# MLP down projection: the chain of Winograd weight sums is shared between Pool and the Vector engine, with the Vector quarter loops reordered to match

A Trainium2 kernel in raw Bass, reviewed for correctness before it was run.

## The reference

~~~python
import numpy as np
import jax
import jax.numpy as jnp
from jax import lax
D_MODEL = 1024
BATCH = 1
SEQ = 512
DEPTH = 2
EPS = 1e-6
ROPE_THETA = 10000.0
NEG = -1e30
TINY = 1e-30
Q_BLOCK = 128
NSA_HEADS = 8
NSA_KV_GROUPS = 2
NSA_HEAD_DIM = 64
CMP_BLOCK = 32
CMP_STRIDE = 16
CMP_HIDDEN = 4 * NSA_HEAD_DIM
SLC_BLOCK = 64
SLC_TOPK = 16
N_LOCAL_FORCED = 2
FORCE_BONUS = 1e4
SLC_Q_BLOCK = 64
WINDOW = 512
MLA_HEADS = 8
MLA_Q_LORA = 256
MLA_KV_LORA = 128
MLA_NOPE = 64
MLA_ROPE = 32
MLA_V = 64
D_FF = 4 * D_MODEL
NSA_Q_COLS = NSA_HEADS * NSA_HEAD_DIM
NSA_KV_COLS = 2 * NSA_KV_GROUPS * NSA_HEAD_DIM
NSA_GATE_COLS = 3 * NSA_HEADS
IN_SPLITS = (NSA_Q_COLS, NSA_KV_COLS, NSA_KV_COLS, NSA_KV_COLS, NSA_GATE_COLS,
             MLA_Q_LORA, MLA_KV_LORA, MLA_ROPE, D_MODEL, D_MODEL)
IN_COLS = sum(IN_SPLITS)
kernel_name = 'hybrid_nsa_mla_gated_block'
def rms_norm(x, g):
    xf = x.astype(jnp.float32)
    y = xf * lax.rsqrt(jnp.mean(xf * xf, axis=-1, keepdims=True) + EPS)
    return (y * g.astype(jnp.float32)).astype(x.dtype)
def rope(x, pos):
    d = x.shape[-1]
    inv = ROPE_THETA ** (-jnp.arange(0, d, 2, dtype=jnp.float32) / d)
    ang = pos.astype(jnp.float32)[:, None] * inv[None, :]
    cos, sin = jnp.cos(ang), jnp.sin(ang)
    x1, x2 = jnp.split(x.astype(jnp.float32), 2, axis=-1)
    out = jnp.concatenate([x1 * cos - x2 * sin, x1 * sin + x2 * cos], axis=-1)
    return out.astype(x.dtype)
def masked_softmax(s, mask):
    sf = jnp.where(mask, s.astype(jnp.float32), NEG)
    m = jnp.max(sf, axis=-1, keepdims=True)
    e = jnp.where(mask, jnp.exp(sf - m), 0.0)
    p = e / jnp.maximum(jnp.sum(e, axis=-1, keepdims=True), TINY)
    return p.astype(s.dtype)
def split_cols(t):
    offsets = np.cumsum(np.array(IN_SPLITS))[:-1].tolist()
    return jnp.split(t, offsets, axis=-1)
def overlap_matrix(n_cmp, n_slc):
    start = np.arange(n_cmp) * CMP_STRIDE
    sel = np.arange(n_slc) * SLC_BLOCK
    lo = np.maximum(start[:, None], sel[None, :])
    hi = np.minimum(start[:, None] + CMP_BLOCK, sel[None, :] + SLC_BLOCK)
    return (np.clip(hi - lo, 0, None) / CMP_BLOCK).astype(np.float32)
_gather_bg = jax.vmap(jax.vmap(lambda t, i: t[i]))
def nsa_attention(q_flat, kv_cmp, kv_slc, kv_win, gate_logits, cmp_pe, cmp_w1, cmp_w2, pos):
    B, S, _ = q_flat.shape
    G, R, hd = NSA_KV_GROUPS, NSA_HEADS // NSA_KV_GROUPS, NSA_HEAD_DIM
    scale = hd ** -0.5
    q = rope(q_flat.reshape(B, S, G, R, hd).transpose(0, 2, 3, 1, 4), pos)
    def split_kv(kv):
        a = kv.reshape(B, S, 2, G, hd).transpose(2, 0, 3, 1, 4)
        return rope(a[0], pos), a[1]
    k_c, v_c = split_kv(kv_cmp)
    k_s, v_s = split_kv(kv_slc)
    k_w, v_w = split_kv(kv_win)
    n_cmp = (S - CMP_BLOCK) // CMP_STRIDE + 1
    blk_idx = jnp.arange(n_cmp)[:, None] * CMP_STRIDE + jnp.arange(CMP_BLOCK)[None, :]
    def compress(t, j):
        tb = t[:, :, blk_idx] + cmp_pe[j]
        h = jax.nn.silu(tb.reshape(B, G, n_cmp, CMP_BLOCK * hd) @ cmp_w1[j])
        return h @ cmp_w2[j]
    kc = compress(k_c, 0)
    vc = compress(v_c, 1)
    cmp_end = jnp.arange(n_cmp) * CMP_STRIDE + CMP_BLOCK - 1
    cmp_mask = cmp_end[None, :] <= pos[:, None]
    s_cmp = jnp.einsum('bgrsd,bgnd->bgrsn', q, kc) * scale
    p_cmp = masked_softmax(s_cmp, cmp_mask)
    o_cmp = jnp.einsum('bgrsn,bgnd->bgrsd', p_cmp, vc)
    n_slc = S // SLC_BLOCK
    k_top = min(SLC_TOPK, n_slc)
    ov = jnp.asarray(overlap_matrix(n_cmp, n_slc))
    imp = jnp.einsum('bgrsn,nj->bgsj', p_cmp.astype(jnp.float32), ov)
    blk = jnp.arange(n_slc)[None, :]
    cur = (pos // SLC_BLOCK)[:, None]
    causal = blk <= cur
    forced = (blk == 0) | ((cur - blk >= 0) & (cur - blk < N_LOCAL_FORCED))
    score = jnp.where(causal, imp + jnp.where(forced, FORCE_BONUS, 0.0), NEG)
    vals, sel_idx = lax.top_k(score, k_top)
    sel_ok = vals > 0.5 * NEG
    QS = SLC_Q_BLOCK
    nq = S // QS
    qc = jnp.moveaxis(q.reshape(B, G, R, nq, QS, hd), 3, 0)
    ic = jnp.moveaxis(sel_idx.reshape(B, G, nq, QS, k_top), 2, 0)
    okc = jnp.moveaxis(sel_ok.reshape(B, G, nq, QS, k_top), 2, 0)
    pc = pos.reshape(nq, QS)
    def slc_block(args):
        qb, ib, okb, tb = args
        tok = (ib[..., None] * SLC_BLOCK + jnp.arange(SLC_BLOCK)).reshape(
            ib.shape[:-1] + (ib.shape[-1] * SLC_BLOCK,))
        kg = _gather_bg(k_s, tok)
        vg = _gather_bg(v_s, tok)
        mask = jnp.repeat(okb, SLC_BLOCK, axis=-1) & (tok <= tb[:, None])
        s = jnp.einsum('bgrqd,bgqtd->bgrqt', qb, kg) * scale
        p = masked_softmax(s, mask[:, :, None])
        return jnp.einsum('bgrqt,bgqtd->bgrqd', p, vg)
    o_slc = lax.map(slc_block, (qc, ic, okc, pc))
    o_slc = jnp.moveaxis(o_slc, 0, 3).reshape(B, G, R, S, hd)
    nb = S // Q_BLOCK
    pad = ((0, 0), (0, 0), (WINDOW, 0), (0, 0))
    band = jnp.arange(nb)[:, None] * Q_BLOCK + jnp.arange(Q_BLOCK + WINDOW)[None, :]
    kband = jnp.moveaxis(jnp.pad(k_w, pad)[:, :, band], 2, 0)
    vband = jnp.moveaxis(jnp.pad(v_w, pad)[:, :, band], 2, 0)
    kpos = band - WINDOW
    qw = jnp.moveaxis(q.reshape(B, G, R, nb, Q_BLOCK, hd), 3, 0)
    pw = pos.reshape(nb, Q_BLOCK)
    def win_block(args):
        qb, kb, vb, tq, tk = args
        diff = tq[:, None] - tk[None, :]
        mask = (tk[None, :] >= 0) & (diff >= 0) & (diff < WINDOW)
        s = jnp.einsum('bgrqd,bgkd->bgrqk', qb, kb) * scale
        p = masked_softmax(s, mask)
        return jnp.einsum('bgrqk,bgkd->bgrqd', p, vb)
    o_win = lax.map(win_block, (qw, kband, vband, pw, kpos))
    o_win = jnp.moveaxis(o_win, 0, 3).reshape(B, G, R, S, hd)
    g = jax.nn.sigmoid(gate_logits).reshape(B, S, 3, G, R).transpose(2, 0, 3, 4, 1)[..., None]
    o = g[0] * o_cmp + g[1] * o_slc + g[2] * o_win
    return o.transpose(0, 3, 1, 2, 4).reshape(B, S, NSA_HEADS * hd)
def mla_attention(cq, ckv, k_rope_raw, q_norm, kv_norm, w_uq, w_ukv, pos):
    B, S, _ = cq.shape
    H = MLA_HEADS
    dq = MLA_NOPE + MLA_ROPE
    q = (rms_norm(cq, q_norm) @ w_uq).reshape(B, S, H, dq).transpose(0, 2, 1, 3)
    q = jnp.concatenate([q[..., :MLA_NOPE], rope(q[..., MLA_NOPE:], pos)], axis=-1)
    kv = (rms_norm(ckv, kv_norm) @ w_ukv).reshape(B, S, H, MLA_NOPE + MLA_V).transpose(0, 2, 1, 3)
    k_nope, v = kv[..., :MLA_NOPE], kv[..., MLA_NOPE:]
    k_pe = rope(k_rope_raw[:, None], pos)
    k = jnp.concatenate([k_nope, jnp.broadcast_to(k_pe, (B, H, S, MLA_ROPE))], axis=-1)
    scale = dq ** -0.5
    nb = S // Q_BLOCK
    qc = jnp.moveaxis(q.reshape(B, H, nb, Q_BLOCK, dq), 2, 0)
    pc = pos.reshape(nb, Q_BLOCK)
    def blk(args):
        qb, tq = args
        s = jnp.einsum('bhqd,bhkd->bhqk', qb, k) * scale
        p = masked_softmax(s, tq[:, None] >= pos[None, :])
        return jnp.einsum('bhqk,bhkd->bhqd', p, v)
    o = jnp.moveaxis(lax.map(blk, (qc, pc)), 0, 2).reshape(B, H, S, MLA_V)
    return o.transpose(0, 2, 1, 3).reshape(B, S, H * MLA_V)
def setup_inputs(seed: int = 0) -> dict:
    key = jax.random.key(seed)
    ks = jax.random.split(key, 20)
    L = DEPTH
    hd = NSA_HEAD_DIM
    def nrm(k, shape, scale):
        return jax.random.normal(k, shape, jnp.float32) * scale
    def gain(k, shape):
        return 1.0 + nrm(k, shape, 0.02)
    return {
        'x': nrm(ks[0], (BATCH, SEQ, D_MODEL), 1.0),
        'attn_norm': gain(ks[1], (L, D_MODEL)),
        'w_in': nrm(ks[2], (L, D_MODEL, IN_COLS), D_MODEL ** -0.5),
        'cmp_pe': nrm(ks[3], (L, 2, CMP_BLOCK, hd), 0.1),
        'cmp_w1': nrm(ks[4], (L, 2, CMP_BLOCK * hd, CMP_HIDDEN), (CMP_BLOCK * hd) ** -0.5),
        'cmp_w2': nrm(ks[5], (L, 2, CMP_HIDDEN, hd), CMP_HIDDEN ** -0.5),
        'nsa_w_o': nrm(ks[6], (L, NSA_Q_COLS, D_MODEL), NSA_Q_COLS ** -0.5),
        'mla_q_norm': gain(ks[7], (L, MLA_Q_LORA)),
        'mla_kv_norm': gain(ks[8], (L, MLA_KV_LORA)),
        'mla_w_uq': nrm(ks[9], (L, MLA_Q_LORA, MLA_HEADS * (MLA_NOPE + MLA_ROPE)), MLA_Q_LORA ** -0.5),
        'mla_w_ukv': nrm(ks[10], (L, MLA_KV_LORA, MLA_HEADS * (MLA_NOPE + MLA_V)), MLA_KV_LORA ** -0.5),
        'mla_w_o': nrm(ks[11], (L, MLA_HEADS * MLA_V, D_MODEL), (MLA_HEADS * MLA_V) ** -0.5),
        'w_out': nrm(ks[12], (L, D_MODEL, D_MODEL), D_MODEL ** -0.5),
        'mlp_norm': gain(ks[13], (L, D_MODEL)),
        'w_up': nrm(ks[14], (L, D_MODEL, D_FF), D_MODEL ** -0.5),
        'w_down': nrm(ks[15], (L, D_FF, D_MODEL), D_FF ** -0.5),
        'final_norm': gain(ks[16], (D_MODEL,)),
    }
def reference(x, attn_norm, w_in, cmp_pe, cmp_w1, cmp_w2, nsa_w_o, mla_q_norm, mla_kv_norm,
              mla_w_uq, mla_w_ukv, mla_w_o, w_out, mlp_norm, w_up, w_down, final_norm):
    S = x.shape[1]
    pos = jnp.arange(S, dtype=jnp.int32)
    for l in range(DEPTH):
        xn = rms_norm(x, attn_norm[l])
        (nsa_q, kv_c, kv_s, kv_w, nsa_g, cq, ckv, k_rope_raw,
         gate_a, gate_b) = split_cols(xn @ w_in[l])
        o_a = nsa_attention(nsa_q, kv_c, kv_s, kv_w, nsa_g, cmp_pe[l], cmp_w1[l], cmp_w2[l], pos)
        o_b = mla_attention(cq, ckv, k_rope_raw, mla_q_norm[l], mla_kv_norm[l],
                            mla_w_uq[l], mla_w_ukv[l], pos)
        merged = (jax.nn.sigmoid(gate_a) * (o_a @ nsa_w_o[l])
                  + jax.nn.sigmoid(gate_b) * (o_b @ mla_w_o[l]))
        x = x + merged @ w_out[l]
        hn = rms_norm(x, mlp_norm[l])
        x = x + jnp.square(jax.nn.relu(hn @ w_up[l])) @ w_down[l]
    return rms_norm(x, final_norm)
_drawn_inputs = setup_inputs
def setup_inputs(seed=0):
    import zlib
    import numpy as np
    out = dict(_drawn_inputs(seed))
    spreads = {}
    factors = {'attn_norm': 8.0,
     'cmp_pe': 2.711,
     'mla_q_norm': 8.0,
     'mla_kv_norm': 8.0,
     'final_norm': 2.846}
    for name, (base, spread) in spreads.items():
        noise = np.random.default_rng([zlib.crc32(name.encode()), seed]).standard_normal(out[name].shape)
        drawn = base * np.exp(spread * noise) if base else spread * noise
        out[name] = jnp.asarray(drawn.astype(out[name].dtype))
    for name, factor in factors.items():
        out[name] = (out[name] * factor).astype(out[name].dtype)
    return out
~~~

## The kernel before

This version passed the check below.

Parts that the change does not touch are left out, as marked.

~~~python
from contextlib import ExitStack
import concourse.bass as bass
from concourse import mybir
F32 = mybir.dt.float32
R32 = mybir.dt.float32r
BF16 = mybir.dt.bfloat16
ACT = mybir.ActivationFunctionType
ALU = mybir.AluOpType
AX = mybir.AxisListType
P = 128
L = 2
S = 512
D = 1024
KT = D // P
QT = S // P
HD = 64
HEADS = 8
PAIRS = HEADS // 2
N_CMP = (S - 32) // 16 + 1
NC = 32
EPS = 1e-6
TINY = 1e-30
NSA_SCALE = HD ** -0.5
MLA_SCALE = 96 ** -0.5
NGATE = 2 * KT
PREFIX = [("KC", 0), ("VC", 0), ("KS", 0), ("V", 0), ("KW", 0), ("V", 1), ("Q", 0), ("CQ", 0), ("Q", 1), ("CQ", 1),
          ("W1", 0), ("CQ", 2), ("W1", 1), ("Q", 2), ("W1", 2), ("MISC", 0), ("W1", 3), ("Q", 3), ("W1", 4), ("GATE", 0),
          ("GATE", 1), ("W1", 5), ("W2K", 0), ("GATE", 2), ("W1", 6), ("GATE", 3), ("W1", 7), ("GATE", 4), ("W2V", 0)]
FIRST_GATE, EARLY = 5, 13
DURING = [("GATE", i) for i in range(FIRST_GATE, EARLY)] + [("MLA", 0)] + [("GATE", i) for i in range(EARLY, NGATE)]
LATE = [("MLA", 1), ("MLA", 2), ("WA", 0), ("MLA", 3), ("WA", 1), ("WA", 2), ("WA", 3)]
UNITS = PREFIX + DURING + LATE
UNIT = {item: u for u, item in enumerate(UNITS)}
U_WB = len(UNITS)
U_OUT = U_WB + KT // 2
U_MLP = U_OUT + KT
QUARTERS = 4
U_QUARTER = 2 * KT
NU = U_MLP + QUARTERS * U_QUARTER
SMALL_UNITS = ("W1", "W2K", "W2V")
SMALL = [u for u, item in enumerate(UNITS) if item[0] in SMALL_UNITS]
BIG = [u for u in range(NU) if u not in SMALL]
SN = {u: n for n, u in enumerate(SMALL)}
BN = {u: b for b, u in enumerate(BIG)}
NS, NB = len(SMALL), len(BIG)
BN.update({NU + b: NB + b for b in range(2)})
SMALL_AT = {("CQ", 1): [1], ("CQ", 2): [2], ("Q", 2): [3], ("MISC", 0): [4], ("Q", 3): [5],
# ... lines 48 to 53 left out
NSA_JOBS = [(t, e, br, qt) for t in range(PAIRS) for e in range(2) for br in range(2) for qt in reversed(range(QT))]
MLA_JOBS = [(t, e, 0, qt) for t in range(PAIRS) for e in range(2) for qt in reversed(range(QT))]
JOBS = NSA_JOBS + MLA_JOBS
NJ, NSA_NJ = len(JOBS), len(NSA_JOBS)
NHP = NJ // QT
NHEAD = 2 * HEADS
PT_STEP = 384
PT_LEN = 3 * PT_STEP + S
LAG_SUM, LAG_T, LAG_SPLIT, LAG_PV, LAG_O = 2, 4, 5, 7, 8
STEPS = NJ + LAG_O + 2
LATE_AT = {STEPS - 5: [0, 2], STEPS - 4: [1, 3], STEPS - 3: [4, 5]}
LATE_ROW = {m: j + 1 for m, j in ((2, NJ - 5), (3, NJ - 4), (4, NJ - 3), (5, NJ - 1))}
PROB_ROWS = [0, 1, 2, 3, 6]
PIECES = 4
FIRST_STEPS = [0, 0, 1, 1, 2, 3, 4, 5, 6, 7, 8, 9]
FILL = {i: [] for i in range(STEPS)}
FILL[10].append((("WT", 0), 0))
FILL[12].append((("WT", 1), 0))
for n in range(len(DURING) * PIECES):
    at = FIRST_STEPS[n] if n < 3 * PIECES else 11 + (n - 3 * PIECES) * 4 // 3
    FILL[at].append((DURING[n // PIECES], n % PIECES))
for item, steps in ((("MLA", 1), (65, 66, 67, 71)), (("MLA", 2), (73, 74, 75, 78)), (("WA", 0), (76, 77, 79, 80)),
                    (("MLA", 3), (81, 82, 83, 86)), (("WA", 1), (84, 85, 87, 88)), (("WA", 2), (90, 91, 93, 94)),
# ... lines 77 to 79 left out
FIRST_STEP = {item: min(i for i in FILL if (item, 0) in FILL[i]) for item in DURING + LATE}
LAST_STEP = {item: max(i for i in FILL if any(item == x for x, _ in FILL[i])) for item in DURING + LATE}
SPLIT_STEP = {}
# ... lines 83 to 85 left out
KEY_STEP = {(0, 0): FIRST_STEP["MLA", 0] + 5, (0, 1): FIRST_STEP["MLA", 0] + 8,
            (1, 0): FIRST_STEP["MLA", 1] + 2, (1, 1): FIRST_STEP["MLA", 1] + 5}
VECTOR_RESTS = [UNIT["MLA", 3]]
# ... lines 89 to 97 left out
FIRST_TILES = [("KC", 0), ("VC", 0), ("KS", 0), ("KW", 0), ("Q", 0), ("CQ", 0), ("Q", 1), ("CQ", 1), ("CQ", 2), ("CM", 0),
               ("Q", 2), ("MISC", 0), ("CB", 0), ("CB", 1), ("GT", 0), ("Q", 3), ("HT", 0), ("GATE", 0), ("GATE", 1),
               ("W2K", 0), ("GATE", 2), ("CS", 0), ("GATE", 3), ("CS", 1), ("GATE", 4), ("HT", 1), ("W2V", 0)]
ENDED = [(i, tile_of(*piece)) for i in range(STEPS) for piece in FILL[i] if ends(*piece)]
TILES = FIRST_TILES + [t for _, t in ENDED]
TILE = {t: g for g, t in enumerate(TILES)}
G_OUT = len(TILES)
G_MLP = G_OUT + KT
NG = G_MLP + QUARTERS * U_QUARTER
GFREE0 = KT + 4
EMPTY = {}
for i, t in ENDED:
    EMPTY[t] = max([i + 1] + list(EMPTY.values()))
EMPTY_AT = {i: [t for t in EMPTY if EMPTY[t] == i] for i in range(-2, STEPS + 1)}
BANK = {t: g % 4 for g, t in enumerate(FIRST_TILES)}
# ... lines 113 to 117 left out
LAST_BANKS = [0, 1, 4, 5]
BANKS = [BANK[t] for t in TILES] + [LAST_BANKS[n % 4] for n in range(NG - G_OUT)]
BEFORE = [max([h for h in range(g) if BANKS[h] == BANKS[g]],
              default=max([-len(LAST_BANKS)] + [h - NG for h in range(NG) if BANKS[h] == BANKS[g]])) for g in range(NG)]
LAST_T = [max(g for g, t in enumerate(FIRST_TILES) if BANK[t] == 2 + i) for i in range(2)]
ROPED = [("KC", 0), ("KS", 0), ("KW", 0), ("Q", 0), ("Q", 1), ("Q", 2), ("Q", 3)]
PR_ATTN, PR_MLP, PR_QN, PR_KVN, PR_PE, NPAR = 0, 8, 16, 18, 19, 51
QK_AFTER = [NSA_NJ // 2, NSA_NJ, NSA_NJ + 8, NSA_NJ + 16]
V_AFTER = [8, NSA_NJ // QT, NSA_NJ // QT + 2, NSA_NJ // QT + 4]
MHI, MLO = {}, {}
# ... lines 128 to 139 left out
NMHI, NMLO = len(MHI), len(MLO)
AREA = 10240
SUPERS = KT // 2
HALF = S // 2
A11, A12, A22, S1, S2, S3, S4 = range(7)
B11, B22, B21, T1, T2, T3, T4 = range(7)
PRODUCTS = [(A11, B11, 2, 0), (S2, T2, 2, 1), (S1, T1, 3, 0), (S3, T3, 3, 1), (A12, B21, 0, 1), (S4, B22, 0, 0),
# ... lines 147 to 158 left out
def build(nc, units, units_n, params, x_in, tables, cf32, cmasks, gates_dram, out):
    ctx = ExitStack()
    with ctx:
        def sb(name, shape, dt):
            return ctx.enter_context(nc.sbuf_tensor(name, shape, dt))
        def bank(name):
            return ctx.enter_context(nc.psum_tensor(name, [P, 512], F32))
        def sem(name):
            return ctx.enter_context(nc.semaphore(name))
        x = sb("x", [P, KT, S], F32)
        stage = sb("stage", [P, 2, 1024], F32)
        wsplit = sb("wsplit", [P, 2, 2, 1024], R32)
        xg = sb("xg", [P, 2, KT, S], R32)
        with nc.sbuf_tensor("halves", [P, 2, SUPERS, 7, HALF], R32) as halves:
            with nc.sbuf_tensor("dsplit", [P, 2, 2, 7, 2, P], R32) as dsplit:
                with nc.sbuf_tensor("wsum", [P, 4, 2 * P], F32) as wsum0:
                    with nc.sbuf_tensor("upair", [P, 2, HALF], F32) as upair:
# ... lines 176 to 178 left out
        with nc.sbuf_tensor("csq", [P, 3, S], F32) as csq:
            pass
        pcT = sb("pcT", [P, 2, 2, S], R32)
        with nc.sbuf_tensor("narrow", [P, 2, 2, 1024], R32) as narrow:
            with nc.sbuf_tensor("stage_n", [P, 2, 1024], F32) as stage_n:
# ... lines 184 to 187 left out
        F = sb("F", [P, 8, S], F32)
        E = sb("E", [P, 6, S], F32)
        Y = sb("Y", [P, 2, S], F32)
# ... lines 191 to 206 left out
        QS = area[:, 0:4096].rearrange("p (h n) -> p h n", h=HEADS)
        KN = area[:, 4096:8192].rearrange("p (g b c n) -> p b g c n", b=2, g=2, c=2)
        VN = area[:, 8192:10240].rearrange("p (t b g n) -> p t b g n", t=QT, b=2, g=2)
        MQ = area[:, 0:4096].rearrange("p (s e c n) -> p s e c n", s=2, e=2, c=2)
        MK = area[:, 4096:8192].rearrange("p (s e c n) -> p s e c n", s=2, e=2, c=2)
        MV = [pcT[:, 0, :, :].rearrange("p c n -> p (c n)").rearrange("p (t e n) -> p t e n", t=QT, e=2),
              area[:, 8192:9216].rearrange("p (t e n) -> p t e n", t=QT, e=2)]
        H = area[:, 0:8192].rearrange("p (c m n) -> p c m n", c=2, m=KT)
        PT = area_b[:, :].rearrange("p (s c n) -> p s c n", s=2, c=2)
        TB = area_b[:, 0:4096].rearrange("p (k j c n) -> p k j c n", k=2, j=16, c=2)
        HK = area_b[:, 4096:4352].rearrange("p (c j n) -> p c j n", c=2, j=2)
        kcmp = area_b[:, S + PT_STEP:S + PT_STEP + 4 * NC].rearrange("p (c n) -> p c n", c=2)
        HV = area_b[:, 4352:5376].rearrange("p (c j g n) -> p c j g n", c=2, j=2, g=2)
# ... lines 220 to 223 left out
        cosR, sinR = Y[:, 0, :], Y[:, 1, :]
        wsum = [wsum0[:, :, :], E[:, 4:6, :].rearrange("p a (b n) -> p (a b) n", b=2)]
        mixed = [F[:, 4:8, :].rearrange("p a (b n) -> p (a b) n", b=2), E[:, 0:4, :].rearrange("p a (b n) -> p (a b) n", b=2)]
        U2, U3, U4, U1 = upair[:, 0, :], upair[:, 1, :], kpe[:, 0:HALF], kpe[:, HALF:S]
        G = [bank("G0"), bank("G1")]
        SB = [bank("S0"), bank("S1")]
        TP = [bank("T0"), bank("T1")]
        O = [bank("O0"), bank("O1")]
        PS = G + TP + O
        SETS = [[G[0], G[1], O[0], O[1]], [SB[0], SB[1], TP[0], TP[1]]]
# ... lines 234 to 245 left out
        def staged(u):
            return stage_n[:, SN[u] % 2, :] if u in SN else stage[:, BN[u] % 2, :]
        def split_begins(eng, l, u, f=0):
            if u in SN:
# ... lines 250 to 253 left out
        def down_landed(eng, l, k, f):
            b = BN[U_MLP + KT + k]
            eng.wait_ge(s_w[b % 2], l * (8 * NB) + f * (16 * KT) + (b // 2 + 1) * 16)
        def down_slot(k):
            return BN[U_MLP + KT + k] % 2
        def split_rounded(eng, l, u, f=0):
# ... lines 260 to 326 left out
        s_gst = sems("s_gst0", "s_gst1")
        s_ald = sems("s_ald0", "s_ald1")
        s_gld = sems("s_gld0", "s_gld1", "s_gld2", "s_gld3", "s_gld4", "s_gld5")
        s_hcp, s_hsum, s_ht, s_hs = sems("s_hcp", "s_hsum", "s_ht", "s_hs")
        s_hT, s_hThi = sems("s_hT", "s_hThi")
        s_kchi = sem("s_kchi")
        s_cs, s_cmax, s_cexp, s_cw = sems("s_cs", "s_cmax", "s_cexp", "s_cw")
        s_cT, s_cThi = sems("s_cT", "s_cThi")
        s_scores, s_max, s_exp, s_rsum, s_scl = sems("s_scores", "s_max", "s_exp", "s_rsum", "s_scl")
        s_trans, s_phi, s_plo = sems("s_trans", "s_phi", "s_plo")
        s_pv = sem("s_pv")
        s_ohi, s_ofree, s_olo = sems("s_ohi", "s_ofree", "s_olo")
        s_mready, s_mhi, s_mlo = sems("s_mready", "s_mhi", "s_mlo")
        s_mab, s_mg, s_mghi, s_mglo = sems("s_mab", "s_mg", "s_mghi", "s_mglo")
        s_hsq, s_hmix, s_hpart, s_hhi, s_hlo = sems("s_hsq", "s_hmix", "s_hpart", "s_hhi", "s_hlo")
        s_mixpart, s_sumpart, s_wsum, s_dhi = sems("s_mixpart", "s_sumpart", "s_wsum", "s_dhi")
        s_prod, s_u1, s_u2, s_u, s_xp = sems("s_prod", "s_u1", "s_u2", "s_u", "s_xp")
        s_xs, s_turned, s_fina, s_find = sems("s_xs", "s_turned", "s_fina", "s_find")
        s_out, s_outp = sems("s_out", "s_outp")
        s_stand = sem("s_stand")
        s_carry = sem("s_carry")
        s_dvec = sem("s_dvec")
        block = ctx.enter_context(nc.Block())
        @block.sync
        def _(sp):
            def load(n, eng_slot):
                sp.dma_start(stage[:, eng_slot, :], units[bass.ds(n, 1)].rearrange("o p n -> (o p) n")).then_inc(s_w[eng_slot], 16)
            def load_narrow(n, slot):
                sp.dma_start(stage_n[:, slot, :], units_n[bass.ds(n, 1)].rearrange("o p n -> (o p) n")).then_inc(s_wn[slot], 16)
            sp.dma_start(par_all[:, :], params).then_inc(s_params, 16)
            sp.dma_start(stage[:, 0, 0:512], units[0][:, 0:512]).then_inc(s_wfirst, 16)
            sp.dma_start(stage[:, 0, 512:1024], units[0][:, 512:1024]).then_inc(s_w[0], 16)
            for i in range(1, 4):
                sp.dma_start(x[:, 2 * i:2 * i + 2, :], x_in[:, 2 * i:2 * i + 2, :]).then_inc(s_x[i + 1], 16)
            sp.dma_start(stage[:, 1, :], units[1]).then_inc(s_w[1], 16)
            for l in range(L):
                for u in range(U_MLP):
# ... lines 364 to 390 left out
        def _(pool):
# ... lines 392 to 398 left out
            for l in range(L):
                def key_rest(br):
                    pool.wait_ge(s_rhi, l * 6 + (br + 1))
                    for gr in range(2):
                        src = F[64 * gr:64 * gr + 64, 4 + (br + 1) % 2, :]
                        for hf in range(2):
                            ins = pool.tensor_tensor(KN[64 * hf:64 * hf + 64, br, gr, 1, :], src,
                                                     KN[64 * gr:64 * gr + 64, br, gr, 0, :], ALU.subtract)
                    ins.then_inc(s_kl, 1)
                def scale(j):
# ... lines 409 to 414 left out
                def split_lo(u):
                    split_rounded(pool, l, u)
                    pool.tensor_tensor(wslot(u)[:, 1, :], staged(u), wslot(u)[:, 0, :], ALU.subtract)\
                        .then_inc(s_wlo[BN[u] % 2], 1)
                def store_gate(i):
# ... lines 420 to 422 left out
                def output_rest(n, scaled):
                    half_ = slice(64 * (n % 2), 64 * (n % 2) + 64)
                    pool.wait_ge(s_scl, l * NJ + scaled)
                    pool.wait_ge(s_ofree, l * NHEAD + (n + 1))
                    pool.tensor_tensor(o_place(n, 1), F[half_, 5, :], F[half_, 4, :], ALU.add)\
                        .then_inc(s_olo, 1)
                    pool.wait_ge(s_olo, l * NHEAD + (n + 1))
# ... lines 430 to 433 left out
                def mla_key_rest(p, e, scaled):
# ... lines 435 to 437 left out
                    pool.wait_ge(s_mhi, l * NMHI + (MHI["PE", p, e] + 1))
                    pool.tensor_tensor(MK[64:128, p, e, 1, :], kpe[64:128, :], MK[64:128, p, e, 0, :], ALU.subtract)\
                        .then_inc(s_mlo, 1)
                    pool.wait_ge(s_mlo, l * NMLO + (MLO["PE", p, e] + 1))
                def mla_query_rest(p, e):
                    pool.wait_ge(s_mhi, l * NMHI + (MHI["MQ", p, e] + 1))
                    pool.tensor_tensor(MQ[:, p % 2, e, 1, :], E[:, e, :], MQ[:, p % 2, e, 0, :], ALU.subtract)\
                        .then_inc(s_mlo, 1)
                def load_gate(m):
# ... lines 447 to 467 left out
                pool.wait_ge(s_csq, l * 3 + 2)
                pool.tensor_tensor(csq[:, 0, :], csq[:, 0, :], csq[:, 1, :], ALU.add).then_inc(s_csum, 1)
                for i in range(FIRST_GATE):
                    store_gate(i)
# ... lines 472 to 503 left out
                def full_square(f, m):
                    p = m // 2
                    pool.wait_ge(s_gfree, l * NG + f * U_QUARTER + (G_MLP + m + 1 + GFREE0))
                    if p >= 2:
                        pool.wait_ge(s_hlo, l * (QUARTERS * SUPERS) + f * SUPERS + (p - 1))
                    y = Y[:, m % 2, :].rearrange("p (b n) -> p b n", b=2)
                    pool.tensor_tensor(mixed[p % 2][:, 2 * (m % 2):2 * (m % 2) + 2, :], y, y, ALU.mult).then_inc(s_hsq, 1)
                def mixtures(f, p):
                    b = mixed[p % 2]
                    b12, b11, b22, b21, t1, t2, t3, t4 = (b[:, i, :] for i in range(8))
                    pool.wait_ge(s_hsq, l * (QUARTERS * KT) + f * KT + (2 * p + 2))
                    pool.tensor_tensor(t1, b12, b11, ALU.subtract).then_inc(s_mixpart, 1)
                    pool.tensor_tensor(t3, b22, b12, ALU.subtract)
                    pool.wait_ge(s_mixpart, l * (QUARTERS * KT) + f * KT + (2 * p + 1))
                    pool.tensor_tensor(t2, b22, t1, ALU.subtract).then_inc(s_mixpart, 1)
                    pool.wait_ge(s_mixpart, l * (QUARTERS * KT) + f * KT + (2 * p + 2))
                    pool.tensor_tensor(t4, b21, t2, ALU.subtract).then_inc(s_hmix, 1)
                def weight_sums(f, k):
                    w = stage[:, down_slot(k), :].rearrange("p (a n) -> p a n", a=4)
                    a21, a11, a12, a22 = (w[:, i, :] for i in range(4))
                    s1, s2, s3, s4 = (wsum[k % 2][:, i, :] for i in range(4))
                    down_landed(pool, l, k, f)
                    pool.tensor_tensor(s1, a21, a22, ALU.add).then_inc(s_sumpart, 1)
                    pool.tensor_tensor(s3, a11, a21, ALU.subtract)
                    pool.wait_ge(s_sumpart, l * (QUARTERS * 2 * KT) + f * (2 * KT) + (2 * k + 1))
                    pool.tensor_tensor(s2, s1, a11, ALU.subtract).then_inc(s_sumpart, 1)
                    pool.wait_ge(s_sumpart, l * (QUARTERS * 2 * KT) + f * (2 * KT) + (2 * k + 2))
                    pool.tensor_tensor(s4, a12, s2, ALU.subtract).then_inc(s_wsum, 1)
                def common_sums(f, s):
                    pool.wait_ge(s_u, l * (QUARTERS * KT) + f * KT + (2 * s + 1))
                    pool.tensor_tensor(x[:, 2 * s, :], x[:, 2 * s, :], kpe[:, :], ALU.add).then_inc(s_xp, 1)
                    x2 = x[:, 2 * s + 1, :].rearrange("p (b n) -> p b n", b=2)
                    pool.wait_ge(s_u, l * (QUARTERS * KT) + f * KT + (2 * s + 2))
                    pool.tensor_tensor(x2, x2, U3.unsqueeze(1).broadcast_to([P, 2, HALF]), ALU.add).then_inc(s_xp, 1)
                with pool.Fori(0, QUARTERS) as f:
                    for m in range(KT):
                        full_square(f, m)
                        if m % 2 == 1:
                            mixtures(f, m // 2)
                        if m in (5, 6):
                            weight_sums(f, m - 5)
                    for s in range(SUPERS):
                        for k in (2 * s + 2, 2 * s + 3):
                            if k < KT:
# ... lines 548 to 557 left out
        def _(act):
# ... lines 559 to 567 left out
            def square(n, m, x_ready, gain):
                act.wait_ge(s_gfree, x_ready)
                row_square(n, m)
                row_hi(m, gain)
            def root(n, at=SB[1]):
                act.wait_ge(s_ms, n + 1)
                act.activation(rc[:, 1, :], at[:, 0:QT], ACT.Sqrt, scale=1.0 / D, bias=eps).then_inc(s_rms, 1)
            def spread(n):
                act.wait_ge(s_spread, n + 1)
# ... lines 577 to 596 left out
            for l in range(L):
# ... lines 598 to 848 left out
                def down_hi(f, k):
                    down_landed(act, l, k, f)
                    act.wait_ge(s_wused, l * NU + f * U_QUARTER + (U_MLP + KT + k - (10 if k < 2 else 2) + 1 + WUSED0))
                    raw = stage[:, down_slot(k), 2 * P:8 * P].rearrange("p (a b n) -> p a b n", a=3, b=2)
                    act.activation(dsplit[:, k % 2, 0, A11:S1, :, :], raw, ACT.Copy).then_inc(s_dhi, 1)
                    if k >= 2 and k % 2 == 0:
                        first_product(f, k // 2 - 1)
                    act.wait_ge(s_wsum, l * (QUARTERS * KT) + f * KT + (k + 1))
                    act.activation(dsplit[:, k % 2, 0, S1:, :, :], wsum[k % 2].rearrange("p a (b n) -> p a b n", b=2), ACT.Copy)\
                        .then_inc(s_whi, 1)
                def first_product(f, s):
                    act.wait_ge(s_prod, l * (QUARTERS * 3 * SUPERS) + f * (3 * SUPERS) + (3 * s + 1))
                    if s > 0:
                        act.wait_ge(s_xp, l * (QUARTERS * KT) + f * KT + (2 * s - 1))
# ... lines 863 to 868 left out
                def halves_hi(f, p):
                    act.wait_ge(s_hsq, l * (QUARTERS * KT) + f * KT + (2 * p + 2))
                    act.activation(halves[:, 0, p, B11:T1, :], mixed[p % 2][:, 1:4, :], ACT.Copy).then_inc(s_hpart, 1)
                    act.wait_ge(s_hmix, l * (QUARTERS * SUPERS) + f * SUPERS + (p + 1))
                    act.activation(halves[:, 0, p, T1:, :], mixed[p % 2][:, 4:8, :], ACT.Copy).then_inc(s_hhi, 1)
                def up(f):
# ... lines 875 to 913 left out
        def _(dve):
# ... lines 915 to 921 left out
            def row_sum(n, m):
                dve.wait_ge(s_sq, n * KT + (m + 1))
                if m > 0:
                    if m > 1:
                        dve.wait_ge(s_sqadd, n * KT + m)
                    dve.tensor_tensor(F[:, 2, :], F[:, 2, :], F[:, m % 2, :], ALU.add).then_inc(s_sqadd, 2 if m == 1 else 1)
            def masks():
                dve.wait_ge(s_const, 48)
# ... lines 930 to 964 left out
            for l in range(L):
# ... lines 966 to 981 left out
                def rotated(r):
# ... lines 983 to 990 left out
                    own(ROPED[r])
                    dve.tensor_tensor(F[:, 4 + r % 2, :], F[:, 2 + r % 2, :], F[:, r % 2, :], ALU.add).then_inc(s_roped, 1)
                def v_lo():
                    dve.wait_ge(s_vhi, l + 1)
# ... lines 995 to 1020 left out
                def key_sum():
                    dve.wait_ge(s_swap, l + 1)
                    dve.tensor_tensor(kpe[64:128, :], kpe[64:128, :], F[64:128, 6, :], ALU.add).then_inc(s_kpe, 1)
                def nsa_gates():
                    dve.wait_ge(s_tg, l + 1)
                    dve.tensor_scalar(gt[:, :, :], gt[:, :, :], 0.5, 0.5, ALU.mult, ALU.add).then_inc(s_gfree, 1)
                def c_diagonals():
                    dve.wait_ge(s_crms, l + 1)
# ... lines 1029 to 1044 left out
                def c_lo(c):
                    dve.wait_ge(s_chi, l * 3 + (c + 1))
                    dve.tensor_tensor(cn[:, 1, c, :], E[:, c, :], cn[:, 0, c, :], ALU.subtract).then_inc(s_clo, 1)
                def hidden_sum(kind):
                    dve.wait_ge(s_hcp, l * 2 + (kind + 1))
                    dve.tensor_tensor(hid_b, O[kind][0:64, 0:256], hid_a, ALU.add).then_inc(s_hsum, 1)
                def hidden(kind):
                    dve.wait_ge(s_ht, l * 2 + (kind + 1))
                    dve.scalar_tensor_tensor(hid_b, hid_a, 1.0, hid_b, ALU.add, ALU.mult).then_inc(s_hs, 1)
                def hidden_lo(kind):
                    dve.wait_ge(s_hThi, l * 2 + (kind + 1))
# ... lines 1056 to 1069 left out
                def vc_lo():
                    dve.wait_ge(s_kchi, l * 2 + 2)
                    for b in range(4):
                        rows = slice(32 * b, 32 * b + 32)
                        src = g_tile(("W2V", 0))[rows, 0:2 * HD].rearrange("p (g n) -> p g n", g=2)
                        ins = dve.tensor_tensor(vblk[rows, :, b, HD:P], src, vblk[rows, :, b, 0:HD], ALU.subtract)
                    ins.then_inc(s_gfree, 1)
                def compressed_max(i):
# ... lines 1078 to 1082 left out
                    ins = dve.tensor_tensor(F[:, 4 + i, :].rearrange("p (a n) -> p a n", n=NC), sc,
                                            small[:, i, 0:16].unsqueeze(2).broadcast_to([P, 16, NC]), ALU.add)
                    ins.then_inc(s_cmax, 1)
                    dve.wait_ge(s_cmax, l * 2 + (i + 1))
                    dve.sem_inc(s_gfree, 1)
                def compressed_weights(i, part):
# ... lines 1089 to 1095 left out
                    elif part == 1:
                        chain.wait()
                        chain.mark(dve.tensor_reduce(tot, e3, AX.X, ALU.add))
                        chain.wait()
                        chain.mark(dve.tensor_scalar(tot, tot, TINY, None, ALU.max))
# ... lines 1101 to 1110 left out
                def compressed_lo(gr):
                    dve.wait_ge(s_cThi, l * 2 + (gr + 1))
                    dve.tensor_tensor(pcT[:, gr, 1, :], g_tile(("WT", gr))[:, :], pcT[:, gr, 0, :], ALU.subtract)\
                        .then_inc(s_gfree, 1)
                def max_of(i):
                    w = (JOBS[i][3] + 1) * P
                    dve.wait_ge(s_scores, l * NJ + (i + 1))
                    dve.sem_inc(s_mstand, 1)
                    dve.tensor_tensor_reduce(prob(i, w), score_tile(i), maskrow[:, S - w:S], -1.0, 1e38, ALU.add, ALU.min,
                                             nmx[:, i % 4:i % 4 + 1]).then_inc(s_max, 1)
                def sums_of(j):
                    dve.wait_ge(s_exp, l * NJ + (j + 2))
                    dve.reciprocal(rsum[:, j % 8:j % 8 + 2], sums[:, j % 4:j % 4 + 2]).then_inc(s_rsum, 1)
                def probs_lo(j):
                    slot, qt = (j // QT) % 2, JOBS[j][3]
                    dve.wait_ge(s_phi, l * NJ + (j + 1))
                    dve.tensor_tensor(pt_view(slot, 1, qt), tp_view(j % 2, qt), pt_view(slot, 0, qt), ALU.subtract)\
                        .then_inc(s_plo, 1)
                def output_lo(n):
                    half_ = slice(64 * (n % 2), 64 * (n % 2) + 64)
                    dve.wait_ge(s_ohi, l * NHEAD + (n + 1))
                    dve.tensor_tensor(F[half_, 5, :], O[n % 2][0:64, :], o_place(n, 0), ALU.subtract)\
                        .then_inc(s_ofree, 1)
                    if n == NHEAD - 1:
                        dve.wait_ge(s_ofree, l * NHEAD + NHEAD)
                        dve.wait_ge(s_olo, l * NHEAD + (NHEAD - 1))
                        dve.tensor_tensor(o_place(n, 1), F[half_, 5, :], F[half_, 4, :], ALU.add).then_inc(s_olo, 1)
                def mla_rotate(p, e):
                    if p > 0:
# ... lines 1140 to 1142 left out
                def gated_half(m):
# ... lines 1144 to 1154 left out
                    if m >= 6:
                        dve.wait_ge(s_mlo, l * NMLO + (MLO["MQ", 3, m - 6] + 1))
                    dve.scalar_tensor_tensor(half_out[m], E[:, 2 + m % 2, :], 1.0, g_tile(("A", m))[:, :], ALU.add,
                                             ALU.mult).then_inc(s_gfree, 1)
                def mla_k(p):
                    dve.wait_ge(s_mhi, l * NMHI + (MHI["MK", p, 0] + 1))
                    for e in range(2):
                        ins = dve.tensor_tensor(MK[0:64, p % 2, e, 1, :], g_tile(("MK", p, 0))[64 * e:64 * e + 64, :],
                                                MK[0:64, p % 2, e, 0, :], ALU.subtract)
                    ins.then_inc(s_gfree, 1)
                def mla_v(p):
                    dve.wait_ge(s_mhi, l * NMHI + (MHI["MV", p, 0] + 1))
                    src = g_tile(("MV", p, 0))[:, :].rearrange("p (a n) -> p a n", n=HD)
                    both = MV[p % 2][:, :, :, :].rearrange("p t e n -> p (t e) n")
                    dve.tensor_tensor(both[:, :, HD:P], src, both[:, :, 0:HD], ALU.subtract).then_inc(s_gfree, 1)
                def merged_lo(m):
                    dve.wait_ge(s_mghi, l * KT + (m + 1))
                    dve.tensor_tensor(H[:, 1, m, :], F[:, 6 + m % 2, :], H[:, 0, m, :], ALU.subtract).then_inc(s_mglo, 1)
                chain.restart()
                if l == 0:
# ... lines 1175 to 1298 left out
                for m in range(KT):
# ... lines 1300 to 1303 left out
                    late_gate_here(dve, l, m)
                    dve.scalar_tensor_tensor(F[:, 4 + m % 2, :], late_gate[m % 6], 1.0, b_tile(m)[:, :], ALU.add, ALU.mult)\
                        .then_inc(s_mab, 1)
                    if m > 0:
# ... lines 1308 to 1311 left out
                    own(("A", m))
                    dve.tensor_tensor(F[:, 6 + m % 2, :], F[:, 4 + m % 2, :], half_out[m], ALU.add).then_inc(s_mg, 1)
                merged_lo(KT - 1)
                for m in range(KT):
                    dve.wait_ge(s_wused, l * NU + (U_OUT + m + 1 + WUSED0))
                    dve.scalar_tensor_tensor(x[:, m, :], last_tile(m)[:, :], 0.5, x[:, m, :], ALU.mult, ALU.add)\
                        .then_inc(s_gfree, 1)
                    split_lo(l, U_OUT + m + 2)
                    norm_sum(l * 2 + 1, m, par[:, PR_MLP + m:PR_MLP + m + 1])
                def up(f):
                    for m in range(KT):
                        if isinstance(f, int) and m == 0:
                            norm_diagonals(l * 2 + 1)
                            split_lo(l, U_MLP + m + 2, f)
                            dve.wait_ge(s_rs, l * 2 + 2)
                        dve.wait_ge(s_wused, l * NU + f * U_QUARTER + (U_MLP + m + 1 + WUSED0))
                        if m >= 2:
                            dve.wait_ge(s_hsq, l * (QUARTERS * KT) + f * KT + (m - 1))
                        dve.scalar_tensor_tensor(Y[:, m % 2, :], last_tile(m)[:, :], 0.0, rs[:, :], ALU.max, ALU.mult)\
                            .then_inc(s_gfree, 1)
                        if m >= KT - 2:
                            down_raw_lo(f, m + 2 - KT)
                            down_sum_lo(f, m + 2 - KT)
                        elif not (isinstance(f, int) and m == 0):
                            split_lo(l, U_MLP + m + 2, f)
                        if m % 2 == 0 and m > 0:
                            halves_lo(f, m // 2 - 1)
                    halves_lo(f, SUPERS - 1)
                def halves_lo(f, p):
                    dve.wait_ge(s_hpart, l * (QUARTERS * SUPERS) + f * SUPERS + (p + 1))
                    dve.tensor_tensor(halves[:, 1, p, B11:T1, :], mixed[p % 2][:, 1:4, :], halves[:, 0, p, B11:T1, :], ALU.subtract)
                    dve.wait_ge(s_hhi, l * (QUARTERS * SUPERS) + f * SUPERS + (p + 1))
                    dve.tensor_tensor(halves[:, 1, p, T1:, :], mixed[p % 2][:, 4:8, :], halves[:, 0, p, T1:, :], ALU.subtract)\
                        .then_inc(s_hlo, 1)
                def down_raw_lo(f, k):
                    dve.wait_ge(s_dhi, l * (QUARTERS * KT) + f * KT + (k + 1))
                    raw = stage[:, down_slot(k), 2 * P:8 * P].rearrange("p (a b n) -> p a b n", a=3, b=2)
                    dve.tensor_tensor(dsplit[:, k % 2, 1, A11:S1, :, :], raw, dsplit[:, k % 2, 0, A11:S1, :, :], ALU.subtract)
                def down_sum_lo(f, k):
                    u = U_MLP + KT + k
                    split_rounded(dve, l, u, f)
                    dve.tensor_tensor(dsplit[:, k % 2, 1, S1:, :, :], wsum[k % 2].rearrange("p a (b n) -> p a b n", b=2),
                                      dsplit[:, k % 2, 0, S1:, :, :], ALU.subtract).then_inc(s_wlo[BN[u] % 2], 1)
                def product(f, s, n):
                    dve.wait_ge(s_prod, l * (QUARTERS * 3 * SUPERS) + f * (3 * SUPERS) + (3 * s + n))
                def pair(f, s, between):
                    b, a, c, d = SETS[s % 2]
                    product(f, s, 1)
                    dve.wait_ge(s_u1, l * (QUARTERS * SUPERS) + f * SUPERS + (s + 1))
                    dve.tensor_tensor(U2, U1, c[:, HALF:S], ALU.add).then_inc(s_u2, 1)
                    between()
                    product(f, s, 2)
                    dve.wait_ge(s_u2, l * (QUARTERS * SUPERS) + f * SUPERS + (s + 1))
                    dve.tensor_tensor(U4, U2, d[:, 0:HALF], ALU.add).then_inc(s_u, 1)
                    dve.tensor_tensor(x[:, 2 * s + 1, 0:HALF], x[:, 2 * s + 1, 0:HALF], d[:, 0:HALF], ALU.add)
                    dve.tensor_tensor(U3, U2, d[:, HALF:S], ALU.add).then_inc(s_u, 1)
                def pair_first(f, s):
                    at = l * (QUARTERS * KT) + f * KT + 2 * s
                    product(f, s, 3)
                    dve.wait_ge(s_xp, at + 1)
                    dve.tensor_tensor(x[:, 2 * s, :], x[:, 2 * s, :], SETS[s % 2][0][:, :], ALU.add).then_inc(s_gfree, 1)
                def pair_second(f, s):
                    at = l * (QUARTERS * KT) + f * KT + 2 * s
                    dve.wait_ge(s_wused, l * NU + f * U_QUARTER + (U_MLP + KT + 2 * s + 2 + WUSED0))
                    dve.wait_ge(s_xp, at + 2)
                    x21 = x[:, 2 * s + 1, HALF:S]
                    dve.tensor_tensor(x21, x21, SETS[s % 2][1][:, HALF:S], ALU.add).then_inc(s_gfree, 1)
                def last_row(k):
                    if l < L - 1:
                        row_sum(l * 2 + 2, k)
                        row_lo(l * 2 + 2, k, nextgain[:, k:k + 1])
                    elif k < KT - 1:
                        row_sum(l * 2 + 2, k)
                def next_unit_lo():
                    split_rounded(dve, l, NU)
                    first_lo(NU).then_inc(s_lofirst, 1)
                    second_lo(NU).then_inc(s_wlo[BN[NU] % 2], 1)
                up(0)
                with dve.Fori(0, QUARTERS - 1) as f:
                    for s in range(SUPERS):
                        if s < SUPERS - 1:
                            down_raw_lo(f, 2 * s + 2)
                            pair(f, s, lambda: down_sum_lo(f, 2 * s + 2))
                        else:
                            pair(f, s, lambda: split_lo(l, U_MLP + U_QUARTER, f))
                        pair_first(f, s)
                        pair_second(f, s)
                        if s < SUPERS - 1:
                            down_raw_lo(f, 2 * s + 3)
                            down_sum_lo(f, 2 * s + 3)
                        else:
                            split_lo(l, U_MLP + U_QUARTER + 1, f)
                    up(f + 1)
                for s in range(SUPERS):
                    f = QUARTERS - 1
                    if s < SUPERS - 1:
                        down_raw_lo(f, 2 * s + 2)
                        pair(f, s, lambda: down_sum_lo(f, 2 * s + 2))
                    else:
                        pair(f, s, next_unit_lo if l < L - 1 else lambda: None)
                    pair_first(f, s)
                    if s < SUPERS - 1:
                        pair_second(f, s)
                        down_raw_lo(f, 2 * s + 3)
                        down_sum_lo(f, 2 * s + 3)
                        last_row(2 * s)
                    else:
                        last_row(2 * s)
                        pair_second(f, s)
                    last_row(2 * s + 1)
                if l < L - 1:
                    split_lo(l, NU + 1)
            dve.wait_ge(s_rms, L * 2 + 1)
            dve.reciprocal(rc[:, 0, :], rc[:, 1, :]).then_inc(s_rec, 1)
            dve.wait_ge(s_rec, L * 2 + 1)
            for b in range(1, KT, 2):
                dve.wait_ge(s_turned, b + 1)
                dve.tensor_scalar(final[b], turned[b][:, :], rc[:, 0, b % QT:b % QT + 1], None, ALU.mult).then_inc(s_find, 1)
        @block.tensor
        def _(pe):
            def three(dst, a, b, first, last):
# ... lines 1433 to 1454 left out
            for l in range(L):
# ... lines 1456 to 1801 left out
                def down(f):
                    for k in range(KT):
# ... lines 1804 to 1809 left out
                        if s == 0:
                            for pp in range(2):
                                pe.wait_ge(s_hlo, l * (QUARTERS * SUPERS) + f * SUPERS + (2 * h + pp + 1))
                                for n in range(len(PRODUCTS)):
                                    if k == 0 and pp == 0 and PRODUCTS[n][2] == 3:
# ... lines 1815 to 1936 left out
def kernel(**inputs):
# ... lines 1938 to 1949 left out
    ins = {k: nc.dram_tensor(k, v.shape, mb.dt.from_np(v.dtype), kind="ExternalInput").ap() for k, v in arrays.items()}
    gates = nc.dram_tensor("gates", (2 * KT, P, S), mb.dt.float32, kind="Internal").ap()
    out = nc.dram_tensor("out", (KT, P, S), mb.dt.float32, kind="ExternalOutput").ap()
# ... lines 1953 to 1957 left out
~~~

## The change

The four weight sums per down-projection unit were a serial Pool chain with two semaphore waits on Pool's own results. Pool now computes only the two independent sums, s1 and s3. The Vector engine finishes s2 and s4 in a new `second_sums`, placed a step or two ahead of the point where the scalar engine rounds them. This shortens Pool's critical path and spreads the work, with a new semaphore `s_sum2` between the two Vector instructions.

~~~diff
--- before.py
+++ after.py
@@ -338,9 +338,9 @@
         s_ohi, s_ofree, s_olo = sems("s_ohi", "s_ofree", "s_olo")
         s_mready, s_mhi, s_mlo = sems("s_mready", "s_mhi", "s_mlo")
         s_mab, s_mg, s_mghi, s_mglo = sems("s_mab", "s_mg", "s_mghi", "s_mglo")
         s_hsq, s_hmix, s_hpart, s_hhi, s_hlo = sems("s_hsq", "s_hmix", "s_hpart", "s_hhi", "s_hlo")
-        s_mixpart, s_sumpart, s_wsum, s_dhi = sems("s_mixpart", "s_sumpart", "s_wsum", "s_dhi")
+        s_mixpart, s_sumpart, s_sum2, s_wsum, s_dhi = sems("s_mixpart", "s_sumpart", "s_sum2", "s_wsum", "s_dhi")
         s_prod, s_u1, s_u2, s_u, s_xp = sems("s_prod", "s_u1", "s_u2", "s_u", "s_xp")
         s_xs, s_turned, s_fina, s_find = sems("s_xs", "s_turned", "s_fina", "s_find")
         s_out, s_outp = sems("s_out", "s_outp")
         s_stand = sem("s_stand")
@@ -519,17 +519,11 @@
                     pool.wait_ge(s_mixpart, l * (QUARTERS * KT) + f * KT + (2 * p + 2))
                     pool.tensor_tensor(t4, b21, t2, ALU.subtract).then_inc(s_hmix, 1)
                 def weight_sums(f, k):
                     w = stage[:, down_slot(k), :].rearrange("p (a n) -> p a n", a=4)
-                    a21, a11, a12, a22 = (w[:, i, :] for i in range(4))
-                    s1, s2, s3, s4 = (wsum[k % 2][:, i, :] for i in range(4))
                     down_landed(pool, l, k, f)
-                    pool.tensor_tensor(s1, a21, a22, ALU.add).then_inc(s_sumpart, 1)
-                    pool.tensor_tensor(s3, a11, a21, ALU.subtract)
-                    pool.wait_ge(s_sumpart, l * (QUARTERS * 2 * KT) + f * (2 * KT) + (2 * k + 1))
-                    pool.tensor_tensor(s2, s1, a11, ALU.subtract).then_inc(s_sumpart, 1)
-                    pool.wait_ge(s_sumpart, l * (QUARTERS * 2 * KT) + f * (2 * KT) + (2 * k + 2))
-                    pool.tensor_tensor(s4, a12, s2, ALU.subtract).then_inc(s_wsum, 1)
+                    pool.tensor_tensor(wsum[k % 2][:, 0, :], w[:, 0, :], w[:, 3, :], ALU.add)
+                    pool.tensor_tensor(wsum[k % 2][:, 2, :], w[:, 1, :], w[:, 0, :], ALU.subtract).then_inc(s_sumpart, 1)
                 def common_sums(f, s):
                     pool.wait_ge(s_u, l * (QUARTERS * KT) + f * KT + (2 * s + 1))
                     pool.tensor_tensor(x[:, 2 * s, :], x[:, 2 * s, :], kpe[:, :], ALU.add).then_inc(s_xp, 1)
                     x2 = x[:, 2 * s + 1, :].rearrange("p (b n) -> p b n", b=2)
@@ -1335,15 +1329,25 @@
                         elif not (isinstance(f, int) and m == 0):
                             split_lo(l, U_MLP + m + 2, f)
                         if m % 2 == 0 and m > 0:
                             halves_lo(f, m // 2 - 1)
+                        if m in (KT - 3, KT - 2):
+                            second_sums(f, m + 3 - KT)
                     halves_lo(f, SUPERS - 1)
+                    second_sums(f, 2)
                 def halves_lo(f, p):
                     dve.wait_ge(s_hpart, l * (QUARTERS * SUPERS) + f * SUPERS + (p + 1))
                     dve.tensor_tensor(halves[:, 1, p, B11:T1, :], mixed[p % 2][:, 1:4, :], halves[:, 0, p, B11:T1, :], ALU.subtract)
                     dve.wait_ge(s_hhi, l * (QUARTERS * SUPERS) + f * SUPERS + (p + 1))
                     dve.tensor_tensor(halves[:, 1, p, T1:, :], mixed[p % 2][:, 4:8, :], halves[:, 0, p, T1:, :], ALU.subtract)\
                         .then_inc(s_hlo, 1)
+                def second_sums(f, k):
+                    w = stage[:, down_slot(k), :].rearrange("p (a n) -> p a n", a=4)
+                    at = l * (QUARTERS * KT) + f * KT + (k + 1)
+                    dve.wait_ge(s_sumpart, at)
+                    dve.tensor_tensor(wsum[k % 2][:, 1, :], wsum[k % 2][:, 0, :], w[:, 1, :], ALU.subtract).then_inc(s_sum2, 1)
+                    dve.wait_ge(s_sum2, at)
+                    dve.tensor_tensor(wsum[k % 2][:, 3, :], w[:, 2, :], wsum[k % 2][:, 1, :], ALU.subtract).then_inc(s_wsum, 1)
                 def down_raw_lo(f, k):
                     dve.wait_ge(s_dhi, l * (QUARTERS * KT) + f * KT + (k + 1))
                     raw = stage[:, down_slot(k), 2 * P:8 * P].rearrange("p (a b n) -> p a b n", a=3, b=2)
                     dve.tensor_tensor(dsplit[:, k % 2, 1, A11:S1, :, :], raw, dsplit[:, k % 2, 0, A11:S1, :, :], ALU.subtract)
@@ -1393,13 +1397,17 @@
                             down_raw_lo(f, 2 * s + 2)
                             pair(f, s, lambda: down_sum_lo(f, 2 * s + 2))
                         else:
                             pair(f, s, lambda: split_lo(l, U_MLP + U_QUARTER, f))
+                        if s < SUPERS - 1:
+                            second_sums(f, 2 * s + 3)
                         pair_first(f, s)
                         pair_second(f, s)
                         if s < SUPERS - 1:
                             down_raw_lo(f, 2 * s + 3)
                             down_sum_lo(f, 2 * s + 3)
+                        if s < SUPERS - 2:
+                            second_sums(f, 2 * s + 4)
                         else:
                             split_lo(l, U_MLP + U_QUARTER + 1, f)
                     up(f + 1)
                 for s in range(SUPERS):
@@ -1408,13 +1416,17 @@
                         down_raw_lo(f, 2 * s + 2)
                         pair(f, s, lambda: down_sum_lo(f, 2 * s + 2))
                     else:
                         pair(f, s, next_unit_lo if l < L - 1 else lambda: None)
+                    if s < SUPERS - 1:
+                        second_sums(f, 2 * s + 3)
                     pair_first(f, s)
                     if s < SUPERS - 1:
                         pair_second(f, s)
                         down_raw_lo(f, 2 * s + 3)
                         down_sum_lo(f, 2 * s + 3)
+                        if s < SUPERS - 2:
+                            second_sums(f, 2 * s + 4)
                         last_row(2 * s)
                     else:
                         last_row(2 * s)
                         pair_second(f, s)
~~~

## The check

The check is the build for the chip, then a run in the instruction-level simulator with its race detector on. The run must end, and the outputs must be finite and agree with the reference within bounds. The ways it can end:

A. it passes
B. a data race: two accesses to the same memory (SBUF, PSUM or DRAM) that nothing orders, a PSUM bank conflict among them
C. a semaphore race: a wait that different increments can meet, or an increment or clear that is not ordered with a wait and can change what the wait sees
D. deadlock or hang: instructions wait on each other for ever, whether the build finds the cycle, the simulator stops, or the run times out
E. NaN or inf turns up in an output or on the way
F. wrong values: finite, but they differ from the reference by more than the check allows
G. a read of memory that was never written or still holds another tile's data, or an access out of bounds
H. the build refuses the kernel: no space, an operand or instruction that the hardware rules do not allow, or a check of the builder such as low-precision accumulation
I. the chip stops the program with an error

## The review, before the run

**Arithmetic.** With a21, a11, a12, a22 = w[0..3], Pool forms w0+w3 = s1 and w1-w0 = s3. Vector forms s1-w1 = s2 and w2-s2 = s4. These are the old formulas in the same fp32 precision.

**New semaphores.** `s_sumpart` now rises once per unit, and `at = l*(QUARTERS*KT) + f*KT + (k+1)` matches. `up` calls k = 0, 1, 2. The quarter body calls 3, 4 at s=0, then 5, 6 at s=1, then 7 at s=2. That is each k once and in order, so `s_sum2` and `s_wsum` count 8 per quarter. The s2-to-s4 dependence on one engine has its wait, which the Trainium skill's VectorE page requires.

**wsum and stage reuse.** Pool writes `wsum[k % 2]` after `down_landed(k)`. That load should follow `down_sum_lo(k-2)`, the last reader of the slot. Pool's first instruction has no increment but precedes one that has, as in `mixtures`. Safe.

**Deadlock from the new placement.**
- `second_sums(0)` at m=5 needs unit 8 landed, so `split_lo` of unit 6, which ran at m=4.
- `second_sums(1)` at m=6 follows `halves_lo(2)`. It needs the hidden scalar order to put `halves_hi(2)` before the sum half of `down_hi(1)`; the Vector order suggests so.
- `second_sums(2)` follows `halves_lo(3)`, so PE can start.
- k = 3 to 7 each precede the matching `down_sum_lo`.

**Quarter loop under `dve.Fori(0, QUARTERS - 1)`: least trust.** The old `else: split_lo(l, U_MLP + U_QUARTER + 1, f)` belonged to `if s < SUPERS - 1`. The new `if s < SUPERS - 2: second_sums(f, 2 * s + 4)` stands at the same indentation between that `if` and the `else`, so the `else` now belongs to the new `if`. SUPERS is 4. At s=0 and s=1 `second_sums` runs. At s=2 and again at s=3, `split_lo` runs for unit +17. The straight-line last quarter nests its `if` correctly.

**Does the early call at s=2 hang?** Unit +17 shares its stage slot with +15 (k=7). `down_sum_lo(7)` has just released that slot, so the load can proceed. The scalar engine must round +16, do `first_product(3)` and round +17. `first_product(3)` needs `s_xp` at 2*3-1 = 5, which Pool gives after `pair(2)`, and a PE product of s=3. PE writes SETS[1], freed at s=1, and has both splits of k=6 and k=7. Nothing visible needs Vector's s=3, so it probably stalls and then passes.

**What the duplicate breaks.** The first call raises `s_wlo` of the odd-offset slot to the count that releases unit +17.
- At s=3, `split_lo(+16)` inside `pair` releases the load of +18. The sync queue then comes to +19, whose slot is already released by the first `split_lo(+17)`, so that DMA may write `stage`.
- Vector still has the rest of `pair`, `pair_first` and `pair_second` before the second `split_lo(+17)`. That call reads the same stage slot. No semaphore orders it against the DMA of +19.
- It also rewrites the low half of the `wsplit` slot while PE may already read unit +17 there.
- If +19 has landed, the stored rest is weights(+19) minus hi(+17), which would give wrong values later.
- The extra increment stays. From then on `s_wlo` of this slot is one high, so PE can read the rest of +19 before it is written, and +21 can load over an unsplit +19. There is one more per trip: 3 per layer.

`s_wlo` is raised by Vector in program order in this region, so a plain semaphore race is less likely to come first than the conflict on `stage` or `wsplit`. It happens at f=0 of layer 0, long before any output comparison.

**Other.** One more semaphore is unlikely to exceed the 256 on the core, of which some are reserved. Shapes are [P, 256] fp32 throughout, and no new memory is read unwritten.

Chances: A 2%, B 75%, C 5%, D 12%, E 1%, F 3%, G 1%, H 1%, I 0%.

Forecast: B.

## The result

The version failed with a data race.

~~~text
RaceCondition: Single-core race (core 0)
READ(stage) without proper synchronization with prior op WRITE(stage) that updates s_w1 to 560, but this READ only waited on s_w1 >= 544. The prior op is SDMA packets on HWDGE queue of SP (qSPDynamicHW) engines 0,1,2,3,4,5,6,7,8,9,10,11,12,13,14,15 (#86 on engine 0).
Prior Instruction I-204 :  SP DMACopy out=[dt.float32@stage_set+1024:[[2048, 128], [1, 1024]], R64[SP_bcreg0_lo:SP_bcreg0_hi]] in=[dt.float32@units_set:R[SP_tmp_202][[1024, 128], [1, 1024]], R64[SP_bcreg0_lo:SP_bcreg0_hi]] queue=qSPDynamicHW mode=Copy oob_is_err=True cce_op=AluOpType.bypass single_packet=False ant_dge_precooked=True  update:S[s_w1]+=16
Current Instruction I-5955 : DVE TensorTensor wait:S[s_whi]>=R[DVE_tmp_5922] out=[dt.float32r@wsplit_set+3072:[[4096, 128], [1, 1024]]] in=[dt.float32@stage_set+1024:[[2048, 128], [1, 1024]], dt.float32r@wsplit_set+2048:[[4096, 128], [1, 1024]]] op=AluOpType.subtract  update:S[s_wlo1]++1
~~~

## The repair

A later version passed the same check. Against the failing version:

~~~diff
--- before.py
+++ after.py
@@ -1399,22 +1399,22 @@
                         else:
                             pair(f, s, lambda: split_lo(l, U_MLP + U_QUARTER, f))
                         if s < SUPERS - 1:
                             second_sums(f, 2 * s + 3)
                         pair_first(f, s)
                         pair_second(f, s)
                         if s < SUPERS - 1:
                             down_raw_lo(f, 2 * s + 3)
                             down_sum_lo(f, 2 * s + 3)
+                        else:
+                            split_lo(l, U_MLP + U_QUARTER + 1, f)
                         if s < SUPERS - 2:
                             second_sums(f, 2 * s + 4)
-                        else:
-                            split_lo(l, U_MLP + U_QUARTER + 1, f)
                     up(f + 1)
                 for s in range(SUPERS):
                     f = QUARTERS - 1
                     if s < SUPERS - 1:
                         down_raw_lo(f, 2 * s + 2)
                         pair(f, s, lambda: down_sum_lo(f, 2 * s + 2))
                     else:
                         pair(f, s, next_unit_lo if l < L - 1 else lambda: None)
                     if s < SUPERS - 1:
~~~

## Why

The fault is one displaced `else`. Before the change, `split_lo(l, U_MLP + U_QUARTER + 1, f)` belonged to `if s < SUPERS - 1:`, so it ran only at s = 3. The change put `if s < SUPERS - 2:` with `second_sums(f, 2 * s + 4)` in front of that `else`, at the same indentation. SUPERS is 4, so the `else` now runs at s = 2 and again at s = 3. Unit U_MLP + 17 is split twice in each trip of `with dve.Fori(0, QUARTERS - 1) as f:`.

The numbers in the message identify the unit.
- UNITS holds 29 + 12 + 7 = 48 items, so U_WB = 48, U_OUT = 52 and U_MLP = 60. Ten units are narrow, so BN[U_MLP] = 50.
- U_MLP + 17 has b = 67, which is slot 1. By `(b // 2 + 1) * 16` its load brings `s_w[1]` to 34 * 16 = 544 at f = 0 of layer 0.
- U_MLP + 19 has b = 69, also slot 1. Its load brings the semaphore to 560.

The message reports a read that waited for 544 against a write that raises `s_w1` to 560. That is a split of unit +17 against the load of unit +19. A layer-1 wait would start 8 * NB = 912 higher, so this is layer 0.

The operands agree. The read takes all 1024 columns at `stage_set+1024`, subtracts the rounded half at `wsplit_set+2048` and writes `wsplit_set+3072`. It raises `s_wlo1`, as `split_lo` should for slot 1.

The order of events follows.
1. At s = 2 the first `split_lo(+17)` reads stage slot 1 and raises `s_wlo1`. That count tells the load side the slot is empty.
2. At s = 3, `split_lo(l, U_MLP + U_QUARTER, f)` inside `pair` frees slot 0 for unit +18. The load of +19 into slot 1 is then free to follow.
3. After `pair_first` and `pair_second`, the second `split_lo(+17)` reads slot 1 again. Its waits are the ones already met at s = 2, so nothing holds it against the DMA of +19.

The racing read must be the second call. The first call's own increment is what releases the load of +19. The load side's waits are in lines left out, so this step rests on the reported pair and on the earlier version having passed.

The repair gives the `else` back to `if s < SUPERS - 1:` and moves `if s < SUPERS - 2:` below it. `split_lo(+17)` again runs once per trip, at s = 3. The load of +17 is again matched by one increment of `s_wlo1`, given by the split at s = 3, so no second split is left to meet the next load of slot 1. This cures the fault; it adds no wait and hides nothing.

At s = 0 and s = 1 the instructions keep their order. The repair does not touch Pool's shortened `weight_sums`, the new `s_sum2`, the changed `s_sumpart` count, the calls in `up` or the straight-line last quarter. The later version passes with them, so none of them causes the failure.

The evidence does not show whether the bytes had changed when the second read took place. The surplus increments of `s_wlo1`, one per trip, and the second write of the `wsplit` low half while TensorE may be reading it could also do damage. The run stopped before showing either.

## On a chip

Yes, by the code: the second split could subtract unit +17's rounded half from unit +19's bytes and store a wrong low half, and the surplus `s_wlo1` counts could let later readers and loads go early. The Trainium skill's architecture overview calls unsynchronised access to the same memory a real hazard; no chip run is shown.

## The review in hindsight

The review was right in both letter and cause. The deciding step was to ask which `if` the unchanged `else` now belongs to: "so the `else` now belongs to the new `if`". It then took s from 0 to 3 with SUPERS = 4 and found `split_lo` for unit +17 at s = 2 and s = 3.

It went on to name the conflicting write, the DMA of +19 into the same stage slot, and to place it at f = 0 of layer 0. The message confirms both.

It did not work out the semaphore values. BN[U_MLP] = 50 would have given 544 for +17 and 560 for +19 before any run.

Its estimate that the early call at s = 2 would stall and then pass fits the result, since the reported race comes after that call. Its deadlock checks of `second_sums` leaned in part on left-out scalar code; the repair keeps those calls and passes.

## What to carry to other kernels

When a new `if` is put in front of an existing `else` at the same indentation, the `else` changes owner although its own line shows no change in the diff. Re-evaluate the branch for every loop value. Check that code which releases a buffer by raising a semaphore runs as often per filling as the waiting side counts, here once: the second call here passes waits already met and reads a slot that the first call has given away. Compare sibling copies of a loop, since here the straight-line last quarter nested the same line correctly.
